# A change to a kernel

A Trainium2 kernel in raw Bass. Each change is traced through the code before it is run; then its result is given, and at the end why.

## The inputs

From the reference program:

~~~python
D_MODEL = 1024
BATCH = 1
SEQ = 256
DEPTH = 2
GRID_W = 64
CTX_LEN = 256
RET_HEADS = 4
RET_QK_HEAD = 128
RET_V_HEAD = 256
RET_QK_WIDTH = RET_HEADS * RET_QK_HEAD
RET_V_WIDTH = RET_HEADS * RET_V_HEAD
CONV_WIDTH = 1024
CONV_TAPS = 3
D_FF = 2816
CHUNK = 128
N_MOD = 9
ROPE_BASE = 10000.0
NORM_EPS = 1e-6
IN_SECTIONS = (RET_QK_WIDTH, RET_V_WIDTH, RET_QK_WIDTH, RET_V_WIDTH, CONV_WIDTH, CONV_WIDTH, CONV_WIDTH, D_MODEL, D_MODEL)
IN_WIDTH = 2 * RET_QK_WIDTH + 2 * RET_V_WIDTH + 3 * CONV_WIDTH + 2 * D_MODEL
KV_WIDTH = RET_QK_WIDTH + RET_V_WIDTH
kernel_name = "hybrid_retention_shortconv_macaron_dit"
_drawn_inputs = setup_inputs
def setup_inputs(seed: int = 0) -> dict:
    key = jax.random.key(seed)
    ks = jax.random.split(key, 20)
    def nrm(k, shape, scale=1.0):
        return jax.random.normal(k, shape, jnp.float32) * scale
    base_decay = jnp.log1p(-jnp.power(2.0, -5.0 - jnp.arange(RET_HEADS, dtype=jnp.float32)))
    return {
        "x": nrm(ks[0], (BATCH, SEQ, D_MODEL)),
        "c": nrm(ks[1], (BATCH, D_MODEL)),
        "ctx": nrm(ks[2], (BATCH, CTX_LEN, D_MODEL)),
        "c_ctx": nrm(ks[3], (D_MODEL,)),
        "norm_w": 1.0 + nrm(ks[4], (DEPTH, 3, D_MODEL), 0.05),
        "w_mod": nrm(ks[5], (DEPTH, D_MODEL, N_MOD * D_MODEL), 0.3 * D_MODEL ** -0.5),
        "b_mod": nrm(ks[6], (DEPTH, N_MOD * D_MODEL), 0.02),
        "ffn1_w_up": nrm(ks[7], (DEPTH, D_MODEL, 2 * D_FF), D_MODEL ** -0.5),
        "ffn1_w_down": nrm(ks[8], (DEPTH, D_FF, D_MODEL), D_FF ** -0.5),
        "w_in": nrm(ks[9], (DEPTH, D_MODEL, IN_WIDTH), D_MODEL ** -0.5),
        "ret_log_decay": base_decay[None, None, :] * (1.0 + nrm(ks[10], (DEPTH, 2, RET_HEADS), 0.05)),
        "conv_w": nrm(ks[11], (DEPTH, CONV_TAPS, CONV_WIDTH), CONV_TAPS ** -0.5),
        "w_ret_out": nrm(ks[12], (DEPTH, RET_V_WIDTH, D_MODEL), RET_V_WIDTH ** -0.5),
        "w_conv_out": nrm(ks[13], (DEPTH, CONV_WIDTH, D_MODEL), CONV_WIDTH ** -0.5),
        "w_out": nrm(ks[14], (DEPTH, D_MODEL, D_MODEL), D_MODEL ** -0.5),
        "ffn2_w_up": nrm(ks[15], (DEPTH, D_MODEL, 2 * D_FF), D_MODEL ** -0.5),
        "ffn2_w_down": nrm(ks[16], (DEPTH, D_FF, D_MODEL), D_FF ** -0.5),
        "final_norm_w": 1.0 + nrm(ks[17], (D_MODEL,), 0.05),
    }
def setup_inputs(seed=0):
    import zlib
    import numpy as np
    out = dict(_drawn_inputs(seed))
    spreads = {}
    factors = {'c_ctx': 3.007, 'norm_w': 2.982}
    for name, (base, spread) in spreads.items():
        noise = np.random.default_rng([zlib.crc32(name.encode()), seed]).standard_normal(out[name].shape)
        drawn = base * np.exp(spread * noise) if base else spread * noise
        out[name] = __import__('jax').numpy.asarray(drawn.astype(out[name].dtype))
    for name, factor in factors.items():
        out[name] = (out[name] * factor).astype(out[name].dtype)
    return out
~~~

## The kernel

This version passes the check below. Parts that the changes do not touch are left out, as marked.

~~~python
import math
from contextlib import ExitStack
import numpy as np
import concourse.bass as bass
from concourse import mybir
F32 = mybir.dt.float32
F32R = mybir.dt.float32r
ACT = mybir.ActivationFunctionType
ALU = mybir.AluOpType
AXX = mybir.AxisListType.X
P = 128
D = 1024
KT = D // P
NX = 256
NC = 256
DEPTH = 2
HEADS, DK, DV = 4, 128, 256
FF = 2816
JF = FF // P
# ... lines 20 to 22 left out
UW = 1024
SLOTS = 6
LEAD = 3
SECTIONS = 9
COL_K, COL_V, COL_Q, COL_G, COL_CB, COL_CC, COL_CX, COL_GR, COL_GC = (
# ... lines 28 to 34 stand in the diff
def constants():
    p = np.arange(P)
# ... lines 37 to 44 stand in the diff
    inv = (np.float32(ROPE_BASE) ** (-np.arange(n_freq, dtype=np.float32) / np.float32(n_freq))).astype(np.float32)
    pos = np.stack([tok // GRID_W, tok % GRID_W]).astype(np.float32)
    ang = pos[p // 64][:, :] * inv[p % 32][:, None]
# ... lines 48 to 56 left out
    mix[:, CM_CF:CM_CF + 512] = (q + NC - key).reshape(P, 512)
    mix[:, CM_CB:CM_CB + 512] = (NX - q + key).reshape(P, 512)
    return keep, mix
# ... lines 60 to 65 stand in the diff
class Stage:
    def __init__(self, kind, layer, T, which=0):
        self.kind, self.layer, self.T, self.which = kind, layer, T, which
        self.segs = T // NX
        self.cols = slice(0, T)
        self.split = 0
        self.halves = []
class Plan:
    def __init__(self):
        self.uses = [0] * 8
        self.stages = []
        self.u = self.o = self.pr = self.gt = self.hc = self.mix = self.score = self.ov = 0
# ... lines 78 to 84 stand in the diff
def slots_of_mods(stages):
    regions, now = [], []
    for s in stages:
# ... lines 88 to 100 left out
def plan():
    p = Plan()
    def stage(kind, layer, T, units, operands=0, which=0):
# ... lines 104 to 106 left out
        s.rows = kind in ("down", "out") and T == NX
# ... lines 108 to 121 left out
    for layer in range(DEPTH):
        last = layer == DEPTH - 1
# ... lines 124 to 147 left out
    sec, k = 2, 0
# ... lines 149 to 162 left out
    p.c_acc = p.acc(6)
    for at, s in enumerate(p.stages):
        after = p.stages[at + 1] if at + 1 < len(p.stages) else None
# ... lines 166 to 174 stand in the diff
            s.acc = [p.acc(c % 4) for c in range(4)]
            for c in range(4, s.n):
                totals(s.u + c, 1)
# ... lines 178 to 230 left out
        elif s.kind in ("down", "out"):
# ... lines 232 to 243 left out
            for n, h in order:
                p.sq += 1
                s.sq[n, h] = p.sq
                if n:
                    p.add += 1
                    s.add[n, h] = p.add
# ... lines 250 to 253 left out
                s.half_acc[0].append(p.acc(3))
            after.halves = [p.hn, p.hn + 1]
# ... lines 256 to 265 stand in the diff
            if rows and s.kind == "out" and c >= 3:
                slot = SLOTS + c - 4 if c > 3 else SLOTS + 4
            elif rows and s.kind == "up" and c in (6, 7):
                slot = SLOTS + c - 6
            elif rows and s.kind == "down" and JF - 8 <= c < JF - 4:
                slot = SLOTS + c - (JF - 8)
            p.slot[u], p.prior[u] = slot, user.get(slot)
            user[slot] = u
            uses[slot] = p.landed[u] = uses.get(slot, 0) + (32 if s.kind == "up" and slot >= SLOTS else 16)
    return p
def build(nc, x, c, ctx_in, c_ctx, norm_w, w_mod, b_mod, up1, down1, w_in, log_decay, conv_w,
          w_ret, w_conv, w_out, up2, down2, final_w, keep_in, mix_in, out):
    pl = plan()
    stages = pl.stages
    es = ExitStack()
    cursor = [1152]
    def place(name, shape, dt=F32, at=None):
        size = 4 * int(np.prod(shape[1:]))
        if at is None:
            at = cursor[0]
            cursor[0] += (size + 31) // 32 * 32
        return nc.alloc_sbuf_tensor_at(name, shape, dt, offset=at)
    H = place("H", [P, KT, 512])
    XN = place("XN", [P, KT, 2, 512], F32, cursor[0])
    Y = place("Y", [P, KT, 2, 512], F32R)
    zone = cursor[0]
# ... lines 292 to 301 left out
    DEC = place("DEC", [P, HEADS, 4, 256], F32, zone + 32768)
    O = place("O", [P, KT, 512], F32, zone + 32768 + 16384)
    ROT = place("ROT", [P, 2, HEADS, NX], F32, zone + 24576)
    KQH = place("KQH", [P, HEADS, 2, 512], F32R, zone + 32768 + 16384)
    KTT = place("KTT", [P, HEADS, 512], F32, zone + 65536)
    QTT = place("QTT", [P, HEADS, 512], F32, zone + 65536 + 8192)
    KQL = [place(f"KQL{i}", [P, HEADS, 512], F32R, zone + 65536 + 8192 * i) for i in range(2)]
    V = place("V", [P, 4, HEADS * DV], F32R, zone + 65536 + 16384)
    M = place("M", [P, KT, 2, 512], F32R, zone + 65536)
    PARTS = place("PARTS", [P, 2, 2, 512], F32, zone + 90112)
    MODRAW = [place(f"MODRAW{s}", [P, UW], F32, zone + 90112 + 4096 * s) for s in range(2)]
    WM = [place(f"WM{b}", [P, 4, GROUP], F32, zone + 4096 * b) for b in range(16)]
# ... lines 314 to 327 stand in the diff
    SQACC = place("SQACC", [P, 512])
    RB = place("RB", [P, 512])
    CV = place("CV", [P, 512])
    U = place("U", [P, 2, 258])
    MODACC = place("MODACC", [P, 2, UW])
    MT = place("MT", [P, 512])
    MR = place("MR", [P, 64])
    CK = place("CK", [P, CK_W])
    ONES = place("ONES", [P, P])
    VT = place("VT", [P, 256])
    MODS = place("MODS", [P, DEPTH * SECTIONS, 2, KT])
    AMUL = place("AMUL", [P, 2, KT])
    GATE = place("GATE", [P, 2, KT])
    SC = place("SC", [P, 2, KT])
# ... lines 342 to 348 left out
    with es:
        B = [es.enter_context(nc.psum_tensor(f"bank{i}", [P, 512], F32)) for i in range(8)]
        def sem(name):
            return es.enter_context(nc.semaphore(name))
        raw_landed = [sem(f"raw_landed{s}") for s in range(SLOTS + 5)]
        mod_landed = [sem(f"mod_landed{s}") for s in range(2)]
        drained = [sem(f"drained{b}") for b in range(8)]
# ... lines 356 to 361 left out
        ht_turned, row_done, xrow_done, xsq_done, ssb_done = (
            sem("ht_turned"), sem("row_done"), sem("xrow_done"), sem("xsq_done"), sem("ssb_done"))
        xroot_done, xinv_done, xn_left, xn_right, xn_turned, scaled, dense = (
            sem("xroot_done"), sem("xinv_done"), sem("xn_left"), sem("xn_right"), sem("xn_turned"), sem("scaled"),
            sem("dense"))
        hi_done, lo_done, unit_done, half_done, tail_added = (
            sem("hi_done"), sem("lo_done"), sem("unit_done"), sem("half_done"), sem("tail_added"))
        prod_done, ophi_done, oplo_done, mix_done = (
            sem("prod_done"), sem("ophi_done"), sem("oplo_done"), sem("mix_done"))
        sq_done, sqsum_done, ss_done, rb_done = (
            sem("sq_done"), sem("sqsum_done"), sem("ss_done"), sem("rb_done"))
        y_done, yhi_done, ylo_done, amul_done, gate_set = (
            sem("y_done"), sem("yhi_done"), sem("ylo_done"), sem("amul_done"), sem("gate_set"))
        rot_landed = [sem("k_swapped"), sem("q_swapped")]
        rope_part, rope_done = sem("rope_part"), sem("rope_done")
        kq_hi, kq_lo = sem("kq_hi"), sem("kq_lo")
        v_hi, v_lo, p_hi, p_lo = sem("v_hi"), sem("v_lo"), sem("p_hi"), sem("p_lo")
        exp_done, dec_part, dec_done = sem("exp_done"), sem("dec_part"), sem("dec_done")
        score_done, ov_done, osq_done, osum_done, on_done = (
            sem("score_done"), sem("ov_done"), sem("osq_done"), sem("osum_done"), sem("on_done"))
        hss_done, hrb_done = sem("hss_done"), sem("hrb_done")
        half_row_done, half_scaled, half_base_done = (
            sem("half_row_done"), sem("half_scaled"), sem("half_base_done"))
        mod_step, mod_fin, mod_sum, mods_ready = (
            sem("mod_step"), sem("mod_fin"), sem("mod_sum"), sem("mods_ready"))
        small_set, vec_turned, x_turned = (
            sem("small_set"), sem("vec_turned"), sem("x_turned"))
        c_turned, sc_wide, wm_used, cols_done, mods0_done = (
# ... lines 390 to 397 stand in the diff
        last_u = pl.u
        def spare(tensor, j, n):
            return tensor[:, j:j + n, :, HALF:2 * HALF]
        def strip(slot, raw=False):
            home = (S if raw else Z) if slot < SLOTS + 4 else (XN if raw else Y)
            return home, (slot - SLOTS) % 4
        def weights(u, part):
            slot = pl.slot[u]
            if slot < SLOTS:
                return (HI, LO)[part][slot][:, 0:unit_words(u)]
            home, e = strip(slot)
# ... lines 409 to 414 stand in the diff
            home, e = strip(slot)
            return home[:, 4 * e + 2 * part + kk // 4, kk // 2 % 2, at:at + P]
        def gate_row(r, c):
            return H[:, 4 * r + 2 * c:4 * r + 2 * c + 2, HALF:2 * HALF]
        def raw_weights(u):
            slot = pl.slot[u]
            if slot < SLOTS:
                return RAW[slot][:, 0:unit_words(u)]
            home, e = strip(slot, raw=True)
# ... lines 424 to 431 left out
        def drain_wait(eng, acc):
            eng.wait_ge(drained[acc.bank], acc.use)
        def bank_wait(eng, acc):
            if acc.use > 1:
                eng.wait_ge(drained[acc.bank], acc.use - 1)
# ... lines 437 to 454 left out
        def _(sp):
            def load(u, src):
                slot = pl.slot[u]
                if pl.prior[u] is not None:
                    sp.wait_ge(unit_done, pl.prior[u] + 1)
                dst = raw_weights(u)
                if slot < SLOTS:
                    dst = dst.rearrange("p (k n) -> p k n", k=src.shape[1])
                else:
                    dst = dst.rearrange("p c a n -> p (c a) n")
                    if src.shape[1] == KT:
                        for e in range(2):
                            sp.dma_start(dst[:, :, e * P:(e + 1) * P], src.rearrange("p (b e) n -> p b e n", e=2)[:, :, e, :]
                                         ).then_inc(raw_landed[slot], 16)
                        return
                    src = src.rearrange("p k (b n) -> p (k b) n", n=HALF)
                sp.dma_start(dst, src).then_inc(raw_landed[slot], 16)
            def block_of(w, k0, nk, col):
                v = w.rearrange("(k p) n -> p k n", p=P)
                return v[:, k0:k0 + nk, col:col + P]
            for t, src in enumerate((x[0], ctx_in[0])):
                sp.dma_start(XROWS[:, 2 * t:2 * t + 2, :], src.rearrange("(t p) d -> p t d", p=P)
                             ).then_inc(x_landed[t], 16)
                if t == 0:
                    sp.dma_start(CK[:], keep_in).then_inc(keep_landed, 16)
            for s in stages:
                if s.kind == "ada":
                    up_s, wu = follows(s), UP[0][0]
                    def load_mod(b):
                        g, sec, k0 = b // 4, 1 - b % 4 // 2, 4 * (b % 2)
# ... lines 485 to 506 stand in the diff
                        load(s.u + cc, block_of(w, 0, KT, (cc // 2) * P + (cc % 2) * FF))
                elif s.rows:
                    w = (w_out[s.layer] if s.kind == "out" else DOWN[s.which][s.layer])
                    for cc in range(s.n):
                        load(s.u + cc, w.rearrange("(k p) n -> p k n", p=P)[:, cc:cc + 1, :])
                elif s.kind == "down":
                    w = DOWN[s.which][s.layer]
                    for cc in range(s.n):
                        k0 = KT * (cc % 3)
                        load(s.u + cc, block_of(w, k0, min(KT, JF - k0), (cc // 3) * P))
                elif s.kind in ("k", "q", "g", "out", "conv", "gates"):
# ... lines 518 to 522 left out
                    if s.kind == "conv":
                        r = stages[stages.index(s) - 2]
                        sp.wait_ge(ov_done, r.ov + r.nO * HEADS)
                    for cc in range(s.n):
                        if s.wide and s.kind == "conv" and cc == 12:
                            sp.wait_ge(gates_set, 2)
                            sp.wait_ge(ov_done, pl.ov)
                            for i in range(2):
                                sp.dma_start(MODACC[0:1, i, :], MR[:, KT * i:KT * i + KT]).then_inc(gate_rows, 16)
# ... lines 532 to 550 left out
        def _(pe):
            mm = nc.tensor.matmul
# ... lines 553 to 646 left out
            def row_stage(s, X, operands, between=None):
                last = s.n - 5
# ... lines 649 to 679 left out
            def row_units(s, t, between=None):
# ... lines 681 to 684 left out
                for k in range(KT):
# ... lines 686 to 688 left out
                    for cc in range(4):
# ... lines 690 to 696 left out
                        if t == 1 and k == KT - 1:
                            ins.then_inc(unit_done, 1)
            def keep_clock(n, bank=6):
                for _ in range(n):
                    mm(B[bank][:, 0:P], ONES[:], ONES[:], start=True, stop=True)
            def sumsq(s, h):
# ... lines 703 to 705 left out
                mm(B[4][:, 0:HALF], ONES[:], SQACC[:, cols], start=True, stop=True).then_inc(ss_done, 1)
            pe.wait_ge(small_set, 1)
            keep_clock(16, 3)
            pe.wait_ge(keep_landed, 16)
            ident = CK[:, CK_ID:CK_ID + P]
            pe.wait_ge(c_landed, 32)
            nc.tensor.transpose(B[6][:, 0:2 * KT], CROWS[:], ident[0:2 * KT, 0:2 * KT]).then_inc(c_turned, 1)
            keep_clock(6, 3)
            for s in stages:
                T = s.T
                if s.kind == "ada":
# ... lines 717 to 756 stand in the diff
                            if half == 0:
                                bank_wait(pe, s.turn[k])
                            for t in range(2 * half, 2 * half + 2):
                                ins = nc.tensor.transpose(B[s.turn[k].bank][:, t * P:(t + 1) * P],
# ... lines 761 to 763 left out
                    bank_wait(pe, s.vec_acc)
                    pe.wait_ge(vec_landed, 16 * 5)
                    for g in range(2):
# ... lines 767 to 816 stand in the diff
                        row_units(s, 0, lambda: turn_rows(before, 1))
                        row_units(s, 1)
# ... lines 819 to 822 left out
                    for cc in range(4, s.n):
                        unit(s, cc, s.acc[cc], Y)
                elif s.kind == "q":
                    for cc in range(4):
                        unit(s, cc, s.acc[cc], Y)
                elif s.kind == "v":
                    for cc in range(8):
                        half, kp = cc // 4, cc % 4
                        u = s.u + cc
                        pe.wait_ge(lo_done, u + 1)
# ... lines 833 to 841 left out
                        ins.then_inc(unit_done, 1)
# ... lines 843 to 931 left out
                elif s.kind in ("down", "out"):
# ... lines 933 to 942 left out
                    for h, cols in enumerate(HCOLS):
                        for i, u in enumerate(tail):
                            part, to = i % pt, i // pt
# ... lines 946 to 961 left out
        def _(act):
            A = nc.scalar.activation
            split_at = [0]
            def split_upto(u):
                while split_at[0] <= min(u, last_u - 1):
                    v = split_at[0]
                    split_at[0] += 1
                    act.wait_ge(raw_landed[pl.slot[v]], pl.landed[v])
                    A(weights(v, 0), raw_weights(v), ACT.Copy).then_inc(hi_done, 1)
# ... lines 971 to 1053 left out
            def mix_load(s):
                if s.kind == "k":
                    act.wait_ge(unit_done, s.u)
# ... lines 1057 to 1059 left out
            for g, parts in enumerate((
                    ((b_mod[0], 0), (norm_w.rearrange("l i d -> (l i d)"), 72), (final_w, 120)),
                    ((b_mod[1], 0), (conv_w.rearrange("l i d -> (l i d)"), 72)))):
                for src, r in parts:
                    rows = src.rearrange("(r p) -> r p", p=P)
                    act.dma_start(VROWS[r:r + rows.shape[0], g, :], rows).then_inc(vec_landed, 16)
# ... lines 1066 to 1070 left out
            A(SC[:].rearrange("p c k -> p (c k)"), B[6][:, 0:2 * KT], ACT.Silu).then_inc(drained[6], 1)
# ... lines 1072 to 1075 left out
                    act.wait_ge(x_landed[1], 16)
                    act.wait_ge(x_summed, 1)
                A(SQOUT[t % 2][:], XROWS[:, t, :], ACT.Square, accum_out=SS4[:, t:t + 1]).then_inc(x_summed, 1)
# ... lines 1079 to 1094 stand in the diff
                                  scale=AMUL[:, h, k:k + 1]).then_inc(y0_hi, 1)
                    def h_copy(*ks):
                        for k in ks:
                            act.wait_ge(x_turned, k + 1)
                            A(H[:, k, :], B[s.turn[k].bank][:], ACT.Copy).then_inc(drained[s.turn[k].bank], 1)
# ... lines 1100 to 1122 stand in the diff
                        step(s.u + cc)
                        if cc % 2 == 0 and s.wide:
                            if j > 1:
# ... lines 1126 to 1135 left out
                        elif cc % 2 == 0:
                            act.wait_ge(unit_done, s.u + cc + 1)
                            if j > 1:
                                drain_wait(act, s.acc[2 * (j - 2) + 1])
                            A(TMP[:, o % 2, cols], B[s.acc[cc].bank][:, cols], ACT.Silu
                              ).then_inc(drained[s.acc[cc].bank], 1)
# ... lines 1142 to 1399 left out
        def _(dve):
            V_ = nc.vector
            split_at = [0]
            stored = [1]
            def split_upto(u):
                while split_at[0] <= min(u, last_u - 1):
                    v = split_at[0]
                    split_at[0] += 1
                    dve.wait_ge(hi_done, v + 1)
                    V_.tensor_tensor(weights(v, 1), raw_weights(v), weights(v, 0).bitcast(F32), ALU.subtract).then_inc(lo_done, 1)
# ... lines 1410 to 1430 left out
            def mod_store(sec):
                dve.wait_ge(mod_sum, sec - 1)
                total = B[5][:, 0:64].rearrange("p (c m r) -> p c m r", c=2, r=4)
                bias_at = VT_BMOD[sec // SECTIONS] + sec % SECTIONS * KT
                for r in range(4):
                    rows = slice(32 * r, 32 * r + 32)
# ... lines 1437 to 1529 left out
            def gate_row_dense(r, c):
                dve.wait_ge(gate_rows, 32 + 16 * 7)
                rows = MODACC[:, r, :].rearrange("p (q c a b) -> p c a b q", c=2, a=2, b=2)
                V_.tensor_copy(gate_row(r, c).rearrange("p a (b q) -> p a b q", b=2), rows[:, c, :, :, :]).then_inc(dense, 1)
            def row_residual(s, r, t, c):
                i = 2 * t + c
                acc, part = s.acc[i], PARTS[:, c, :, HALF:2 * HALF]
# ... lines 1537 to 1543 left out
            def last_residual(s, e):
                part, x = PARTS[:, 1, :, HALF:2 * HALF], xrow(1, 1)
# ... lines 1546 to 1585 left out
            def merge(s, cc, src, dst=None):
                dve.wait_ge(half_copied, s.hc + cc + 1)
                acc = s.acc[cc]
                V_.tensor_tensor(src if dst is None else dst, B[acc.bank][:, 0:HALF], src, ALU.add
                                 ).then_inc(drained[acc.bank], 1)
            def value_lo(s, half):
                for tt in range(4):
                    dve.wait_ge(v_hi, 8 * s.layer + 4 * half + tt + 1)
                    V_.tensor_tensor(VL[s.layer][half][:, :, tt, :], VR[s.layer][half][:, :, tt, :],
                                     v_half(half, tt).bitcast(F32), ALU.subtract).then_inc(v_lo, 1)
            def operand_lo(s, o, X):
                dve.wait_ge(ophi_done, o + 1)
                V_.tensor_tensor(X[:, o - s.o, 1, s.cols], TMP[:, 2 + o % 2, s.cols],
                                 X[:, o - s.o, 0, s.cols].bitcast(F32), ALU.subtract).then_inc(oplo_done, 1)
            V_.memset(ONES[:], 1.0).then_inc(small_set, 1)
            V_.memset(EPST[:], EPS).then_inc(small_set, 1)
            V_.memset(U[:], 0.0).then_inc(small_set, 1)
# ... lines 1603 to 1630 stand in the diff
                                V_.tensor_scalar(TMP[:, k % 4, cs], XN[:, k, 1, cs], AMUL[:, h, k:k + 1],
                                                 MODS[:, 0, h, k:k + 1], ALU.mult, ALU.add).then_inc(full_done, 1)
                    def y0_low(*ks):
                        for k in ks:
                            dve.wait_ge(y0_hi, 2 * k + 2)
                            dve.wait_ge(full_done, 2 * k + 2)
                            V_.tensor_tensor(Y[:, k, 1, :], TMP[:, k % 4, :], Y[:, k, 0, :].bitcast(F32), ALU.subtract
                                             ).then_inc(y0_lo, 1)
                    def xn(*ks):
                        for k in ks:
                            drain_wait(dve, s.turn[k])
                            V_.tensor_tensor(XN[:, k, 1, :], H[:, k, :], RB[:], ALU.mult).then_inc(xn_done, 1)
                    dve.wait_ge(x_landed[1], 16)
                    V_.scalar_tensor_tensor(TMP[:, 0:2, :].rearrange("p a n -> p (a n)"), XROWS[:, 3, :], 1.0, XROWS[:, 3, :],
                                            ALU.mult, ALU.mult, accum_out=SS4[:, 3:4]).then_inc(ctx_summed, 1)
                    def h_copy(*ks):
                        for k in ks:
                            dve.wait_ge(x_turned, k + 1)
                            V_.tensor_copy(H[:, k, :], B[s.turn[k].bank][:]).then_inc(drained[s.turn[k].bank], 1)
                    h_copy(2)
# ... lines 1651 to 1653 left out
                    for t in range(4):
                        V_.tensor_scalar(DIAG[:, t * P:(t + 1) * P], CK[:, CK_ID:CK_ID + P], RT4[:, t:t + 1], None,
# ... lines 1656 to 1694 stand in the diff
                        step(u)
                        if cc % 2 == 0 and s.wide:
                            merge(s, cc, TMP[:, o % 2, HALF:2 * HALF])
                        elif s.wide:
# ... lines 1699 to 1703 left out
                            V_.tensor_tensor(TMP[:, 2 + o % 2, cols], TMP[:, 2 + o % 2, HALF:2 * HALF], TMP[:, o % 2, cols],
                                             ALU.mult).then_inc(prod_done, 1)
                        elif cc % 2 == 1:
                            if cc > 1:
                                operand_lo(s, o - 1, Z)
                            dve.wait_ge(unit_done, u + 1)
                            drain_wait(dve, s.acc[cc - 1])
                            V_.tensor_tensor(TMP[:, 2 + o % 2, cols], B[s.acc[cc].bank][:, cols], TMP[:, o % 2, cols],
                                             ALU.mult).then_inc(drained[s.acc[cc].bank], 1)
# ... lines 1713 to 1789 left out
                elif s.kind == "v":
# ... lines 1791 to 1793 left out
                    at = stages.index(s)
# ... lines 1795 to 2036 left out
~~~

## The check

Each version is built for the chip and then run in the instruction-level simulator with its race detector on. The run must end, and the outputs must be finite and agree with the reference within bounds. A version can fail by a data race, a semaphore race, a deadlock, NaN or inf, wrong values, a read of memory that it has not written, or a refusal by the build. The simulator fills memory that was never written with NaN and refuses most reads of bytes that still belong to an earlier tile.

## Change 1, to the kernel above

~~~diff
--- before.py
+++ after.py
@@ -28,7 +28,7 @@
     0, 512, 1536, 2048, 3072, 4096, 5120, 6144, 7168)
 VT_BMOD = (0, 128)
 VT_NORM, VT_FINAL, VT_CONV = 72, 120, 200
-CK_ID, CK_QS, CK_COMB, CK_W = 0, 128, 256, 258
+CK_ID, CK_QS, CK_COMB, CK_W = 0, 128, 256, 260
 CM_COS, CM_SIN, CM_REL, CM_RELP, CM_RELN, CM_CF, CM_CB = (
     0, 256, 512, 1024, 1536, 2048, 2560)
 CM_W = 3072
@@ -37,8 +37,8 @@
     keep = np.zeros((P, CK_W), np.float32)
     keep[p, CK_ID + p] = 1.0
     keep[:, CK_QS:CK_QS + P] = (p[:, None] % 32 == p[None, :] % 32)
-    keep[p % 32 == 0, CK_COMB] = 1.0
-    keep[p % 32 == 1, CK_COMB + 1] = 1.0
+    for row in range(4):
+        keep[p % 32 == row, CK_COMB + row] = 1.0
     mix = np.zeros((P, CM_W), np.float32)
     tok = np.arange(NX)
     n_freq = DK // 4
@@ -60,6 +60,7 @@
 HALF = 256
 GROUP = 256
 V_SPARE = (2, 4)
+PAIRS = ((0, 2), (1, 3))
 class Acc:
     def __init__(self, bank, use):
         self.bank, self.use = bank, use
@@ -78,7 +79,7 @@
         self.hn = self.sq = self.add = self.on = self.hh = self.splits = 0
         self.pieces, self.loads, self.totals, self.stores = {}, {}, {}, {}
         self.total_acc = {}
-        self.slot, self.prior, self.landed = {}, {}, {}
+        self.slot, self.prior, self.landed, self.pair = {}, {}, {}, {}
     def acc(self, bank):
         self.uses[bank] += 1
         return Acc(bank, self.uses[bank])
@@ -166,9 +167,9 @@
         if s.kind == "ada":
             s.turn = [p.acc(b) for b in (7, 5, 6, 4, 0, 1, 2, 3)]
             s.vec_acc = p.acc(6)
-            s.rb_acc = p.acc(6)
-            s.rows = [[p.acc(4), p.acc(5)] for g in range(4)]
-            s.cols_acc = [[p.acc(6), p.acc(7)] for g in range(4)]
+            s.rb_acc = p.acc(7)
+            s.rows = [p.acc(4 + g % 2) for g in range(4)]
+            s.cols_acc = [p.acc(7 - g % 2) for g in range(4)]
             after.halves = []
         elif s.kind in ("up", "k"):
             totals(s.u, 4)
@@ -256,10 +257,16 @@
             p.hn += 2
             after.ss_acc = [p.acc(4) for _ in after.halves]
     user, uses = {}, {}
+    for i, pair in enumerate(PAIRS):
+        for e, u in enumerate(pair):
+            p.slot[u], p.prior[u], p.pair[u] = u, None, (i, e)
+        user[2 * i] = user[2 * i + 1] = pair[1]
     for s in p.stages:
         rows = s.layer == DEPTH - 1 and s.T == NX
         for c in range(s.n):
             u = s.u + c
+            if u in p.pair:
+                continue
             slot = (u + (rows and s.kind in ("up", "down"))) % SLOTS
             if s.kind in ("v", "g"):
                 slot = (V_SPARE[s.layer] + 2 + c % 4) % SLOTS
@@ -314,14 +321,16 @@
     XROWS = place("XROWS", [P, 4, D], F32, zone + 65536)
     VROWS = place("VROWS", [P, 2, P], F32, zone + 81920)
     CROWS = place("CROWS", [2 * KT, P], F32, zone + 82944)
-    ADAROWS = place("ADAROWS", [P, 2, 2, GROUP], F32, zone + 83968)
-    SCW = place("SCW", [P, KT, 32], F32, zone + 88064)
+    ADAROWS = place("ADAROWS", [P, 2, GROUP], F32, zone + 83968)
+    SCW = place("SCW", [P, KT, 2, 32], F32, zone + 88064)
     DIAG = place("DIAG", [P, 512], F32, zone + 94208)
     SQOUT = [place(f"SQOUT{t}", [P, D], F32, zone + 90112 + 4096 * t) for t in range(2)]
     S = place("S", [P, JF, 2, 512], F32, zone)
     VR, VL = [[[place(f"{n}{l}{i}", [P, 2, 4, DV], dt, cursor[0] + 4 * UW * (SLOTS * i + V_SPARE[l])) for i in range(2)]
                for l in range(DEPTH)] for n, dt in (("VR", F32), ("VL", F32R))]
     RAW = [place(f"RAW{s}", [P, UW], F32, cursor[0] + 4 * UW * s) for s in range(SLOTS)]
+    RAWP, LOP, HIP = [[place(f"{n}{i}", [P, KT, 2 * P], dt, cursor[0] + 4 * UW * (SLOTS * m + 2 * i)) for i in range(2)]
+                      for m, (n, dt) in enumerate((("RAWP", F32), ("LOP", F32R), ("HIP", F32R)))]
     LO = [place(f"LO{s}", [P, UW], F32R) for s in range(SLOTS)]
     HI = [place(f"HI{s}", [P, UW], F32R) for s in range(SLOTS)]
     TMP = place("TMP", [P, 4, 512])
@@ -390,8 +399,10 @@
             sem("c_turned"), sem("sc_wide"), sem("wm_used"), sem("cols_done"), sem("mods0_done"))
         x_summed, ctx_summed, x_rooted, x_inverse, diag_done, rb0_done = (
             sem("x_summed"), sem("ctx_summed"), sem("x_rooted"), sem("x_inverse"), sem("diag_done"), sem("rb0_done"))
-        xn_done, full_done, y0_hi, y0_lo = (
-            sem("xn_done"), sem("full_done"), sem("y0_hi"), sem("y0_lo"))
+        xn_done, full_done, y0_hi, y0_lo, scale_set = (
+            sem("xn_done"), sem("full_done"), sem("y0_hi"), sem("y0_lo"), sem("scale_set"))
+        pair_hi_done, pair_lo_done = sem("pair_hi_done"), sem("pair_lo_done")
+        pair_landed = [[sem(f"pair_landed{i}{g}") for g in range(4)] for i in range(2)]
         left_done, right_done, out_stored = sem("left_done"), sem("right_done"), sem("out_stored")
         block = es.enter_context(nc.Block())
         UP, DOWN = (up1, up2), (down1, down2)
@@ -409,6 +420,9 @@
             return spare(home, 4 * e + 2 * part, 2)
         def wblock(u, part, kk):
             slot = pl.slot[u]
+            if u in pl.pair:
+                i, e = pl.pair[u]
+                return (HIP, LOP)[part][i][:, kk, e * P:(e + 1) * P]
             if slot < SLOTS:
                 return (HI, LO)[part][slot][:, kk * P:(kk + 1) * P]
             at = HALF + kk % 2 * P
@@ -485,22 +499,15 @@
                         w = w_mod[0].rearrange("(k p) n -> p k n", p=P)
                         sp.dma_start(WM[b][:], w[:, k0:k0 + 4, sec * D + g * GROUP:sec * D + (g + 1) * GROUP]
                                      ).then_inc(wm_landed[b], 16)
-                    def load_up(cc):
-                        load(up_s.u + cc, block_of(wu, 0, KT, (cc // 2) * P + (cc % 2) * FF))
-                    load_mod(0)
-                    load_mod(1)
-                    load_up(0)
-                    load_mod(2)
-                    load_mod(3)
-                    load_up(1)
-                    load_mod(4)
-                    load_mod(5)
-                    load_up(2)
-                    load_mod(6)
-                    load_mod(7)
-                    load_up(3)
-                    for b in range(8, 16):
-                        load_mod(b)
+                    def load_pair(i, g):
+                        v = wu.rearrange("(k p) n -> p k n", p=P)
+                        sp.dma_start(RAWP[i][:, 2 * g:2 * g + 2, :], v[:, 2 * g:2 * g + 2, i * FF:i * FF + 2 * P]
+                                     ).then_inc(pair_landed[i][g], 16)
+                    for g in range(4):
+                        for b in range(4 * g, 4 * g + 4):
+                            load_mod(b)
+                        for i in range(2):
+                            load_pair(i, g)
                 elif s.kind == "up":
                     w = UP[s.which][s.layer]
                     for cc in range(0 if s.halves else 4, s.n):
@@ -717,40 +724,47 @@
                     up_s = follows(s)
                     def modulation(b):
                         g, sec = b // 4, 1 - b % 4 // 2
-                        acc = s.rows[g][sec]
-                        if b % 2 == 0:
+                        acc = s.rows[g]
+                        if b % 4 == 0:
                             bank_wait(pe, acc)
                         pe.wait_ge(wm_landed[b], 16)
                         for kk in range(4):
-                            ins = mm(B[acc.bank][32 * kk:32 * kk + 32, 0:GROUP], SCW[:, 4 * (b % 2) + kk, :],
-                                     WM[b][:, kk, :], start=(b % 2 == 0), stop=(b % 2 == 1),
+                            ins = mm(B[acc.bank][32 * kk:32 * kk + 32, 0:GROUP], SCW[:, 4 * (b % 2) + kk, sec, :],
+                                     WM[b][:, kk, :], start=(b % 4 == 0), stop=(b % 4 == 3),
                                      tile_position=(0, 32 * kk))
                         ins.then_inc(wm_used, 1)
-                    def columns(g, sec):
-                        acc = s.cols_acc[g][sec]
+                    def columns(g):
+                        acc = s.cols_acc[g]
                         bank_wait(pe, acc)
-                        drain_wait(pe, s.rows[g][sec])
+                        drain_wait(pe, s.rows[g])
                         for m in range(2):
-                            ins = mm(B[acc.bank][:, 2 * m:2 * m + 2], ADAROWS[:, g % 2, sec, m * P:(m + 1) * P],
-                                     CK[:, CK_COMB:CK_COMB + 2], start=True, stop=True)
+                            ins = mm(B[acc.bank][:, 4 * m:4 * m + 4], ADAROWS[:, g % 2, m * P:(m + 1) * P],
+                                     CK[:, CK_COMB:CK_COMB + 4], start=True, stop=True)
                         ins.then_inc(cols_done, 1)
-                    def first_units(ks, units):
+                    def pair_ready(done, last, g, i):
+                        if g < 3:
+                            pe.wait_ge(done, 2 * g + i + 1)
+                        else:
+                            pe.wait_ge(last, 2 * i + 2)
+                    def high_high(k, units):
+                        pe.wait_ge(y0_hi, 2 * k + 2)
                         for cc in units:
-                            if 0 in ks:
+                            if k == 0:
                                 bank_wait(pe, up_s.acc[cc])
-                                pe.wait_ge(lo_done, up_s.u + cc + 1)
-                        for k in ks:
-                            pe.wait_ge(y0_hi, 2 * k + 2)
-                            for cc in units:
-                                for w in (HI, LO):
-                                    mm(B[cc][:], w[cc][:, k * P:(k + 1) * P], Y[:, k, 0, :],
-                                       start=(k == 0 and w is HI), stop=False)
-                            pe.wait_ge(y0_lo, k + 1)
-                            for cc in units:
-                                ins = mm(B[cc][:], HI[cc][:, k * P:(k + 1) * P], Y[:, k, 1, :],
-                                         start=False, stop=(k == KT - 1))
-                                if k == KT - 1:
-                                    ins.then_inc(unit_done, 1)
+                            if k % 2 == 0:
+                                pair_ready(pair_hi_done, hi_done, k // 2, cc % 2)
+                            mm(B[cc][:], wblock(cc, 0, k), Y[:, k, 0, :], start=(k == 0), stop=False)
+                    def high_low(k, units):
+                        pe.wait_ge(y0_lo, k + 1)
+                        for cc in units:
+                            mm(B[cc][:], wblock(cc, 0, k), Y[:, k, 1, :], start=False, stop=False)
+                    def low_high(k, units):
+                        for cc in units:
+                            if k % 2 == 0:
+                                pair_ready(pair_lo_done, lo_done, k // 2, cc % 2)
+                            ins = mm(B[cc][:], wblock(cc, 1, k), Y[:, k, 0, :], start=False, stop=(k == KT - 1))
+                            if k == KT - 1:
+                                ins.then_inc(unit_done, 1)
                     for half in range(2):
                         pe.wait_ge(x_landed[half], 16)
                         for k in range(KT):
@@ -767,50 +781,40 @@
                         n = P if g == 0 else 120
                         nc.tensor.transpose(B[6][:, g * P:g * P + n], VROWS[0:n, g, :], ident[0:n, 0:n]
                                             ).then_inc(vec_turned, 1)
-                    pe.wait_ge(sc_wide, 1)
-                    modulation(0)
-                    drain_wait(pe, s.turn[0])
-                    keep_clock(3, s.turn[0].bank)
-                    modulation(1)
+                    drain_wait(pe, s.turn[7])
+                    keep_clock(3, s.turn[7].bank)
                     bank_wait(pe, s.rb_acc)
                     pe.wait_ge(diag_done, 4)
-                    mm(B[6][:], ONES[:], DIAG[:], start=True, stop=True).then_inc(rb0_done, 1)
-                    columns(0, 1)
-                    drain_wait(pe, s.turn[6])
-                    keep_clock(5, s.turn[6].bank)
+                    mm(B[s.rb_acc.bank][:], ONES[:], DIAG[:], start=True, stop=True).then_inc(rb0_done, 1)
+                    pe.wait_ge(sc_wide, 2)
+                    modulation(0)
+                    modulation(1)
+                    keep_clock(4, s.turn[7].bank)
                     modulation(2)
-                    keep_clock(3, s.turn[6].bank)
+                    keep_clock(3, s.turn[7].bank)
                     modulation(3)
-                    keep_clock(2, s.turn[6].bank)
-                    columns(0, 0)
-                    drain_wait(pe, s.turn[7])
-                    keep_clock(5, s.turn[7].bank)
-                    first_units((0, 1), (0,))
-                    modulation(4)
-                    modulation(5)
-                    first_units((0, 1), (1,))
-                    columns(1, 1)
-                    first_units((0, 1), (2,))
-                    modulation(6)
-                    modulation(7)
-                    columns(1, 0)
-                    first_units((0, 1), (3,))
-                    first_units((2,), range(4))
-                    first_units((3,), (0, 1))
-                    for b in range(8, 12):
-                        modulation(b)
-                    first_units((3,), (2, 3))
-                    columns(2, 1)
-                    columns(2, 0)
-                    for b in range(12, 16):
-                        modulation(b)
-                    first_units((4,), range(4))
-                    columns(3, 1)
-                    columns(3, 0)
-                    first_units((5,), range(4))
-                    first_units((6, 7), (0, 1))
-                    first_units((6, 7), (2,))
-                    first_units((6, 7), (3,))
+                    keep_clock(2, s.turn[7].bank)
+                    columns(0)
+                    keep_clock(6, s.turn[7].bank)
+                    for g in range(4):
+                        high_high(2 * g, range(4))
+                        if g < 3:
+                            modulation(4 * g + 4)
+                        high_low(2 * g, range(4))
+                        if g < 3:
+                            modulation(4 * g + 5)
+                        low_high(2 * g, range(4))
+                        if g < 3:
+                            modulation(4 * g + 6)
+                            modulation(4 * g + 7)
+                            high_high(2 * g + 1, range(4))
+                            columns(g + 1)
+                            high_low(2 * g + 1, range(4))
+                            low_high(2 * g + 1, range(4))
+                    for cc in range(4):
+                        high_high(KT - 1, (cc,))
+                        high_low(KT - 1, (cc,))
+                        low_high(KT - 1, (cc,))
                 elif s.kind in ("up", "k"):
                     before = stages[stages.index(s) - 1]
                     if before.kind != "ada" and before.rows:
@@ -1079,16 +1083,23 @@
             for s in stages:
                 T, cols = s.T, s.cols
                 if s.kind == "ada":
-                    def rows_out(g, sec):
-                        acc = s.rows[g][sec]
-                        act.wait_ge(wm_used, 4 * g + 4 - 2 * sec)
+                    def rows_out(g):
+                        acc = s.rows[g]
+                        act.wait_ge(wm_used, 4 * g + 4)
                         if g >= 2:
-                            act.wait_ge(cols_done, 2 * (g - 1) - sec)
-                        A(ADAROWS[:, g % 2, sec, :], B[acc.bank][:, 0:GROUP], ACT.Copy).then_inc(drained[acc.bank], 1)
+                            act.wait_ge(cols_done, g - 1)
+                        A(ADAROWS[:, g % 2, :], B[acc.bank][:, 0:GROUP], ACT.Copy).then_inc(drained[acc.bank], 1)
+                    def pair_hi(i, g):
+                        ks = slice(2 * g, 2 * g + 2)
+                        act.wait_ge(pair_landed[i][g], 16)
+                        ins = A(HIP[i][:, ks, :], RAWP[i][:, ks, :], ACT.Copy)
+                        if g < 3:
+                            ins.then_inc(pair_hi_done, 1)
+                        else:
+                            ins.then_inc(hi_done, 2)
                     def y0(*ks):
                         for k in ks:
                             act.wait_ge(mods0_done, k // 2 + 1)
-                            drain_wait(act, s.cols_acc[k // 2][0])
                             act.wait_ge(xn_done, k + 1)
                             for h, cs in enumerate(HCOLS):
                                 A(Y[:, k, 0, cs], XN[:, k, 1, cs], ACT.Identity, bias=MODS[:, 0, h, k:k + 1],
@@ -1100,23 +1111,13 @@
                     act.wait_ge(x_summed, 3)
                     act.wait_ge(ctx_summed, 1)
                     A(RT4[:], SS4[:], ACT.Sqrt, bias=EPST[:, 0:1], scale=1.0 / D).then_inc(x_rooted, 1)
-                    h_copy(0, 1, 3)
-                    rows_out(0, 1)
-                    h_copy(6)
-                    split_upto(0)
-                    rows_out(0, 0)
-                    y0(0, 1)
-                    split_upto(2)
-                    rows_out(1, 1)
-                    split_upto(3)
-                    rows_out(1, 0)
-                    y0(2, 3)
-                    rows_out(2, 1)
-                    rows_out(2, 0)
-                    y0(4)
-                    rows_out(3, 1)
-                    rows_out(3, 0)
-                    y0(5, 6, 7)
+                    h_copy(0, 3, 1, 5, 6)
+                    for g in range(4):
+                        rows_out(g)
+                        pair_hi(0, g)
+                        pair_hi(1, g)
+                        y0(2 * g, 2 * g + 1)
+                    split_at[0] = 4
                 elif s.kind == "up":
                     for cc in range(s.n):
                         j, o = cc // 2, s.o + cc // 2
@@ -1603,28 +1604,43 @@
             V_.memset(SCW[:], 0.0).then_inc(small_set, 1)
             drain_wait(dve, pl.c_acc)
             dve.wait_ge(small_set, 4)
-            V_.tensor_copy(SCW[:, :, 0:2], SC[:].rearrange("p c k -> p k c")).then_inc(sc_wide, 1)
+            for sec in range(2):
+                V_.tensor_copy(SCW[:, :, sec, 2 * sec:2 * sec + 2], SC[:].rearrange("p c k -> p k c")).then_inc(sc_wide, 1)
             for s in stages:
                 T, cols = s.T, s.cols
                 if s.kind == "ada":
-                    def mods0(g, sec):
-                        acc = s.cols_acc[g][sec]
-                        dve.wait_ge(cols_done, 2 * g + 2 - sec)
-                        at = VT_BMOD[0] + KT * sec + 2 * g
-                        def both(ap):
-                            return ap.rearrange("p (c m) -> p c m", c=1).broadcast_to([P, 2, 2])
-                        V_.tensor_tensor(MODS[:, sec, :, 2 * g:2 * g + 2],
-                                         B[acc.bank][:, 0:4].rearrange("p (m c) -> p c m", c=2),
-                                         both(VT[:, at:at + 2]), ALU.add).then_inc(drained[acc.bank], 1)
+                    def mods0(g):
+                        acc = s.cols_acc[g]
+                        dve.wait_ge(cols_done, g + 1)
+                        drain_wait(dve, s.vec_acc)
+                        bias = VT[:, VT_BMOD[0]:VT_BMOD[0] + 2 * KT].rearrange("p (s k) -> p s k", s=2)[:, :, 2 * g:2 * g + 2]
+                        total = B[acc.bank][:, 0:8].rearrange("p (m s c) -> p s c m", s=2, c=2)
+                        for sec in (1, 0):
+                            ins = V_.tensor_tensor(MODS[:, sec, :, 2 * g:2 * g + 2], total[:, sec, :, :],
+                                                   bias[:, sec:sec + 1, :].broadcast_to([P, 2, 2]), ALU.add)
+                            if sec:
+                                ins.then_inc(scale_set, 1)
+                        ins.then_inc(drained[acc.bank], 1)
+                        dve.wait_ge(scale_set, g + 1)
                         drain_wait(dve, acc)
-                        drain_wait(dve, s.vec_acc)
-                        if sec == 1:
-                            V_.scalar_tensor_tensor(AMUL[:, :, 2 * g:2 * g + 2], MODS[:, 1, :, 2 * g:2 * g + 2], 1.0,
-                                                    both(VT[:, VT_NORM + 2 * g:VT_NORM + 2 * g + 2]),
-                                                    ALU.add, ALU.mult).then_inc(mods0_done, 1)
+                        w = VT[:, VT_NORM + 2 * g:VT_NORM + 2 * g + 2].rearrange("p (c m) -> p c m", c=1).broadcast_to([P, 2, 2])
+                        V_.scalar_tensor_tensor(AMUL[:, :, 2 * g:2 * g + 2], MODS[:, 1, :, 2 * g:2 * g + 2], 1.0, w,
+                                                ALU.add, ALU.mult).then_inc(mods0_done, 1)
+                    def pair_lo(i, g):
+                        ks = slice(2 * g, 2 * g + 2)
+                        if g < 3:
+                            dve.wait_ge(pair_hi_done, 2 * g + i + 1)
+                        else:
+                            dve.wait_ge(hi_done, 2 * i + 2)
+                        ins = V_.tensor_tensor(LOP[i][:, ks, :], RAWP[i][:, ks, :], HIP[i][:, ks, :].bitcast(F32), ALU.subtract)
+                        if g < 3:
+                            ins.then_inc(pair_lo_done, 1)
+                        else:
+                            ins.then_inc(lo_done, 2)
                     def y0_full(*ks):
                         for k in ks:
-                            drain_wait(dve, s.cols_acc[k // 2][0])
+                            dve.wait_ge(mods0_done, k // 2 + 1)
+                            dve.wait_ge(xn_done, k + 1)
                             if k >= 4:
                                 dve.wait_ge(y0_lo, k - 3)
                             for h, cs in enumerate(HCOLS):
@@ -1656,39 +1672,25 @@
                                          ALU.mult).then_inc(diag_done, 1)
                     dve.wait_ge(vec_turned, 2)
                     V_.tensor_copy(VT[:, 0:248], B[6][:, 0:248]).then_inc(drained[6], 1)
-                    h_copy(4)
+                    h_copy(7, 4)
                     dve.wait_ge(rb0_done, 1)
-                    V_.tensor_copy(RB[:], B[6][:]).then_inc(drained[6], 1)
+                    V_.tensor_copy(RB[:], B[s.rb_acc.bank][:]).then_inc(drained[s.rb_acc.bank], 1)
                     drain_wait(dve, s.rb_acc)
-                    xn(0, 1)
-                    mods0(0, 1)
-                    h_copy(5, 7)
-                    split_upto(0)
-                    mods0(0, 0)
-                    y0_full(0)
-                    y0_low(0)
-                    y0_full(1)
-                    y0_low(1)
-                    split_upto(2)
-                    xn(2, 3)
-                    mods0(1, 1)
-                    split_upto(3)
-                    mods0(1, 0)
-                    y0_full(2)
-                    y0_low(2)
-                    y0_full(3)
-                    y0_low(3)
-                    xn(4, 5, 6, 7)
-                    mods0(2, 1)
-                    mods0(2, 0)
-                    y0_full(4)
-                    y0_low(4)
-                    y0_full(5)
-                    y0_low(5)
-                    mods0(3, 1)
-                    mods0(3, 0)
-                    y0_full(6, 7)
-                    y0_low(6, 7)
+                    xn(0, 1, 2, 3, 4, 5)
+                    for g in range(4):
+                        mods0(g)
+                        y0_full(2 * g)
+                        if g:
+                            pair_lo(0, g)
+                        y0_low(2 * g)
+                        if not g:
+                            pair_lo(0, g)
+                        pair_lo(1, g)
+                        y0_full(2 * g + 1)
+                        y0_low(2 * g + 1)
+                        if not g:
+                            xn(6, 7)
+                    split_at[0] = 4
                 elif s.kind == "up":
                     for cc in range(s.n):
                         u, o = s.u + cc, s.o + cc // 2
~~~

### Trace

1. Hunks in order.
 - Constants: `CK_W` 258 to 260, and `CK_COMB` gets four columns.
 - `PAIRS` and `p.pair` are added.
 - ada accumulators: `rb_acc` moves from bank 6 to 7; `rows` becomes one Acc per group on banks 4/5; `cols_acc` one per group on 7/6.
 - Slot plan: units 0 to 3 are fixed in pairs and skipped by the loop.
 - Placement: `ADAROWS` [P,2,256], `SCW` [P,8,2,32], new `RAWP`, `LOP`, `HIP`.
 - Semaphores: `scale_set`, `pair_hi_done`, `pair_lo_done`, `pair_landed[2][4]`.
 - `wblock` gets a pair branch.
 - SP: `load_pair`, 16 `load_mod`.
 - PE: `modulation`, `columns`, `high_high`, `high_low`, `low_high`, new schedule.
 - ACT: `rows_out`, `pair_hi`, new order.
 - DVE: two `SCW` copies, `mods0`, `pair_lo`, new order.

2. Comb and modulation. `SCW[:, k, sec, 2*sec:2*sec+2]` puts c in column 2*sec+c. Order b=0..3 gives sec 1,1,0,0. `start=(b % 4 == 0)` fires once per kk, each on its own 32-partition quadrant, so by the Trainium skill's PSUM page no start clears another's bits. Row 32*kk+2*sec+c then holds the partial sum, and the comb's `p % 32 == row` sums over kk into column 4*m+2*sec+c. `mods0` reads it as "(m s c)" with s=2, c=2. These agree. The zero columns of `SCW` come from the memset, gated by `small_set` >= 4. `sc_wide` reaches 2 after two copies, and the PE waits for 2.

3. Space of the small tensors. `SCW` is 8*2*32*4 = 2048 bytes from zone+88064, ending at 90112, where `SQOUT` begins. `ADAROWS` is 2048 bytes from 83968, ending at 86016. `CK` grows from 1032 to 1040 bytes, and both round to 1056. No collision here.

4. Bank order. Bank 7: turn[0], rb_acc, cols[0], cols[2]. Bank 6: c_acc, turn[2], vec_acc, cols[1], cols[3]. The transposes, `rb0` product and columns are issued in that sequence, each after its bank's first use behind `bank_wait`. H copies: ACT does 0,3,1,5,6 and DVE 2,7,4, so all eight are drained once. The PE's wait on turn[7] needs DVE's `h_copy(7, 4)`, which follows `diag_done` and `vec_turned`, neither of which needs that wait. No cycle appears.

5. Pair counts. ACT's g=0 gives `pair_hi_done` 1 (pair 0) and 2 (pair 1); g=1 gives 3, 4; g=2 gives 5, 6. The PE asks `2 * g + i + 1` with i = cc%2: cc=0 and 2 are pair 0, cc=1 and 3 pair 1, as in `PAIRS`. At g=3, `hi_done` gets 2 then 4, and the waits are `2 * i + 2`, so 2 and 4. The low side has the same arithmetic. `split_at[0] = 4` resumes at unit 4, waiting `hi_done` >= 5. `unit_done` rises by one for each cc at k=7.

6. Slot reuse. `user[0]=user[1]=2`, `user[2]=user[3]=3`. If unit 6 takes slot 0, its load waits `unit_done` >= 3; unit 8 in slot 2 waits 4. `uses` starts empty, so `raw_landed[0]` first reaches 16, and no pair load touches it. Counts hold.

7. Now the addresses of the new tensors. `place` moves `cursor[0]` only under `if at is None`. `RAW` passes `at`: `cursor[0] + 4 * UW * s`. Question: where does the cursor stand when `LO` is placed? Still at the same base, call it C. So LO[s] shares bytes with RAW[s], C to C+24576, consistent with `split_upto` subtracting in place (just as `XN` and `Y` share an address). `HI` takes C+24576 to C+49152. The next line in the diff's context is `TMP`, at C+49152.

8. The pair tensors use `4 * UW * (SLOTS * m + 2 * i)` with m = 0, 1, 2 for RAWP, LOP, HIP.
 - RAWP: C and C+8192, RAW slots 0-3.
 - LOP: C+24576 and C+32768, HI slots 0-3.
 - HIP: C+49152 and C+57344, each 8*256*4 = 8192 bytes.

 There are only two regions below C+49152, yet m=2 indexes a third. HIP0 covers C+49152 to C+57344, which is `TMP` [P,4,512] exactly. HIP1 covers `SQACC` (2048), `RB` (2048), `CV` (2048), and the first 2048 of the 2064 bytes of `U`.

9. Is HIP0 live while TMP is used? Take g=0. ACT: `rows_out(0)`, then `pair_hi(0, 0)` writes `HIP[0][:, 0:2, :]`, 2048 bytes, which are TMP[:, 0, :]. DVE: `mods0(0)`, then `y0_full(0)` writes `TMP[:, k % 4, cs]` with k=0, the same bytes. What DVE waits on: `cols_done` >= 1, drains, `scale_set`, `mods0_done`, `xn_done`. `columns(0)` on the PE waits for `drained` from `rows_out(0)`, an ACT instruction before `pair_hi(0, 0)`. Nothing in the chain waits on `pair_hi_done`; DVE's first wait on it is in `pair_lo(0, 0)`, later. Two unordered writes from different engines to the same bytes.

10. Further at g=0: `pair_lo(0, 0)` comes after `y0_full(0)` and `y0_low(0)` and reads `HIP[0][:, 0:2, :]`. If the ACT write landed first, it reads Y0 values instead of weights. The PE reads `wblock(0, 0, 0)` = `HIP[0][:, 0, 0:P]` in `high_high(0)`, waiting `y0_hi` and `pair_hi_done`, neither of which orders it against DVE's TMP write. Middle trip, k=3: `y0_full(3)` writes TMP[:, 3, :], which is `HIP[0][:, 6:8, :]`, later the g=3 weights. Last trip, k=7: `y0_full(7)` writes that slice again after `pair_hi(0, 3)` while the PE reads it for k=6 and 7. `y0_full` waits there only on `y0_lo` >= 4, `mods0_done` and `xn_done`.

11. HIP1: `pair_hi(1, 1)` writes `HIP[1][:, 2:4, :]`, bytes 2048 to 4096, which are `RB`. DVE's `xn(6, 7)` after g=0 multiplies by `RB[:]`. ACT reaches that write after `y0(0, 1)` and `rows_out(1)`, which need `xn_done` 2 and `wm_used` 8; no wait covers xn(6, 7). A second unordered pair. `pair_hi(1, 3)` also covers most of `U`, previously memset to 0.0; whether `U` is rewritten later lies in lines left out.

12. Could the shared bytes be harmless, as with RAW and LO? That pairing is safe because `hi_done` precedes the in-place subtract. Here the two tenants are separate live values: TMP holds the full Y0 that `y0_low` reads, HIP the high weights that the PE reads through k=7. No line reconciles them.

13. Weighing. Arithmetic, counts, banks and slot reuse are consistent. The placement of HIP at m=2, over TMP and RB, is reached in the first group and depends on no schedule: `pair_hi(0, 0)` against `y0_full(0)` is unordered in every run. The race detector should meet that first; values would be wrong too, but behind it. The forecast is a data race in SBUF.

Verdict before the run: it fails with a data race (chance of passing: 3 in 100).

### Result

The version failed with a data race.

~~~text
RaceCondition: Single-core race (core 0)
WRITE(TMP_133) without proper synchronization with prior op WRITE(HIP0_119) which is Activation instruction #22, but this WRITE is only synchronized with Activation instructions through #21.
Prior Instruction I-13081 : ACT Activation wait:S[pair_landed00]>=16 out=[dt.float32r@HIP0_119_set:[[2048, 128], [1, 512]]] in=[dt.float32@RAWP0_115_set:[[2048, 128], [1, 512]], 0, 1, 0] func=ActivationFunctionType.Copy  update:S[pair_hi_done]++1
Current Instruction I-15960 : DVE TensorScalarPtr wait:S[xn_done]>=1 out=[dt.float32@TMP_133_set:[[2048, 128], [1, 256]]] in=[dt.float32@XN_50_set+512:[[8192, 128], [1, 256]], dt.float32@AMUL_145_set:[[16, 128], [1, 1]], dt.float32@MODS_144_set:[[288, 128], [1, 1]]] op0=AluOpType.mult reverse0=False op1=AluOpType.add reverse1=False apply_transpose=False is_tensor_scalar_addr=False is_scalar_tensor_tensor=False is_tensor_tensor_scan=False negate_second_output=False  update:S[full_done]++1
~~~

## Trying a fix

Steps 8 and 9 found this fault. `HIP0_119`, written by Activation I-13081, lies over `TMP_133`, written by DVE I-15960, which waits only for `xn_done`. A repair must give `RAWP` and `LOP` m = 0, the shared region, and `HIP` m = 1, inside `HI`.

~~~diff
--- before.py
+++ after.py
@@ -331,5 +331,5 @@
     RAW = [place(f"RAW{s}", [P, UW], F32, cursor[0] + 4 * UW * s) for s in range(SLOTS)]
     RAWP, LOP, HIP = [[place(f"{n}{i}", [P, KT, 2 * P], dt, cursor[0] + 4 * UW * (SLOTS * m + 2 * i)) for i in range(2)]
-                      for m, (n, dt) in enumerate((("RAWP", F32), ("LOP", F32R), ("HIP", F32R)))]
+                      for m, n, dt in ((0, "RAWP", F32), (0, "LOP", F32R), (1, "HIP", F32R))]
     LO = [place(f"LO{s}", [P, UW], F32R) for s in range(SLOTS)]
     HI = [place(f"HI{s}", [P, UW], F32R) for s in range(SLOTS)]
~~~

`HIP` now covers `HI` slots 0 to 3 and leaves `TMP`, `SQACC`, `RB`, `CV` and `U` alone. `LOP` overwrites `RAWP` in place, element for element, after `pair_hi_done` or `hi_done`, as `LO` does over `RAW`. Units 6 to 9 reload those slots only behind `unit_done` of both units of a pair. No space is added. What remains is a second fault behind the first, in the new schedule or in left-out lines; the counts in the trace make that less likely. Chance of passing: 85 in 100.

The patched version passed the check.

The run confirms that the one-line patch cures the fault in the simulator; it was not run on a chip. It adds no wait and gives up no part of the change: `RAWP` and `LOP` now share bytes, as `RAW` and `LO` do. The cause's "waits only for `xn_done`" is too narrow, since `y0_full` also waits on `mods0_done`. The "must" in the repair is too strict: any bytes for `HIP` would do whose other tenants are ordered against it by waits.

## Why change 1 failed

The deciding rule is from the code and message: one address, two live tenants, no wait between them. `TMP` takes its bytes by advancing the cursor, before the change and after it; the change laid `HIP0` on those bytes.

A chip is harmed (not run). DVE passes `pair_lo(0, 3)` before `y0_full(7)`, which overwrites `HIP[0][:, 6:8, :]`. `high_low(7, ...)` waits `y0_lo` >= 8, so the PE then multiplies by Y0 values instead of weights.

The trace in hindsight. The forecast was right, and for the real cause. Steps 7 and 8 decided it by adding up the addresses behind `cursor[0]`, and step 9 found the pair of writes that the message names. Recounted: 49152 for HIP0, 57344 for HIP1, and 2048 bytes per two-k slice all hold. Step 11's second fault, HIP1 over `RB`, was not the one reported. The patched version does not have it, because HIP1 then lies at C+32768, inside `HI`. `U` is clear of it for the same reason, so the left-out lines that step 11 points to no longer matter here.

To carry over. When a change adds tensors at hand-computed offsets from a cursor that such placements do not advance, compare each tensor's byte range with that of every other tensor. Where two overlap and both are in use, look for waits that order one tenant's reads and writes against the other's.
